# A change to a kernel

A Trainium2 kernel in raw Bass. Each change is traced through the code before it is run; then its result is given, and at the end why.

## The inputs

From the reference program:

~~~python
D_MODEL = 1024
BATCH = 1
SEQ = 512
DEPTH = 1
CHUNK = 64
Q_BLOCK = 128
POOL_WIDTH = D_MODEL // 2
POOL_WINDOWS = (2, 4, 8, 16)
N_POOL_GROUPS = len(POOL_WINDOWS)
POOL_GROUP = POOL_WIDTH // N_POOL_GROUPS
SB_HEAD_DIM = 64
SB_HEADS = (D_MODEL // 2) // SB_HEAD_DIM
SB_WIDTH = SB_HEADS * SB_HEAD_DIM
IN_WIDTH = POOL_WIDTH + 3 * SB_WIDTH
N_BRANCHES = 2
D_FF = 4 * D_MODEL
RMS_EPS = 1e-6
DEPTH_2 = 2
N_META = 16
N_A_LAYERS = DEPTH_2 // 2
N_B_LAYERS = DEPTH_2 - N_A_LAYERS
NORM_EPS = 1e-6
GDN_QK_HEADS = 8
GDN_V_HEADS = 16
GDN_DK = 128
GDN_DV = 128
GDN_CONV = 4
GDN_CHUNK = 64
GDN_QK_W = GDN_QK_HEADS * GDN_DK
GDN_V_W = GDN_V_HEADS * GDN_DV
GDN_CONV_W = 2 * GDN_QK_W + GDN_V_W
GDN_IN_W = GDN_CONV_W + GDN_V_W + 2 * GDN_V_HEADS
MLA_HEADS = 16
MLA_NOPE = 128
MLA_ROPE = 64
MLA_V = 128
MLA_Q_RANK = 256
MLA_KV_RANK = 128
MLA_QK = MLA_NOPE + MLA_ROPE
MLA_V_W = MLA_HEADS * MLA_V
MLA_IN_W = MLA_Q_RANK + MLA_V_W
ROPE_THETA = 10000.0
def setup_inputs(seed=0):
    out = dict(first_inputs(seed))
    for name, value in second_inputs(seed + 1).items():
        if name != "x":
            out[name + "_2"] = value
    return out
def setup_inputs(seed=0):
    import zlib
    import numpy as np
    out = dict(_drawn_inputs(seed))
    spreads = {}
    factors = {'pool_scale': 3.732,
     'b_gate': 8.0,
     'g_post_mix': 3.021,
     'g_pre_mlp': 3.278,
     'g_post_mlp': 3.426,
     'pre_norm_2': 2.696,
     'post_norm_2': 3.822,
     'gdn_out_norm_2': 5.064,
     'kv_norm_2': 5.725,
     'kv_latent_norm_2': 5.904,
     'mla_q_latent_norm_2': 8.0}
    for name, (base, spread) in spreads.items():
        noise = np.random.default_rng([zlib.crc32(name.encode()), seed]).standard_normal(out[name].shape)
        drawn = base * np.exp(spread * noise) if base else spread * noise
        out[name] = __import__('jax').numpy.asarray(drawn.astype(out[name].dtype))
    for name, factor in factors.items():
        out[name] = (out[name] * factor).astype(out[name].dtype)
    return out
~~~

## The kernel

This version passes the check below. Parts that the changes do not touch are left out, as marked.

~~~python
import concourse.bass as bass
import numpy as np
from concourse import mybir
from contextlib import ExitStack
F32 = mybir.dt.float32
FR = mybir.dt.float32r
BF16 = mybir.dt.bfloat16
ALU = mybir.AluOpType
ACT = mybir.ActivationFunctionType
AX = mybir.AxisListType
P = 128
D = 1024
KT = D // P
SEQ, META = 512, 16
T = META + SEQ
HALF = T // 2
PW = KT * P
RING = 4
AHEAD = 2
NG = 4
HG = 4
UNITS = tuple((2 * p + a, i) for p in range(2) for a, i in
              ((0, 0), (1, 2), (0, 1), (1, 3), (1, 0), (0, 2), (1, 1), (0, 3)))
CHUNKS = 5
# ... lines 25 to 31 left out
P_FF = P_OUT + 8
P_GDN = P_FF + 64
# ... lines 34 to 75 left out
def two(ap):
    return ap.rearrange("p (a b) -> p a b", a=2)
def build(nc, A, out):
    ctx = ExitStack()
    with ctx:
# ... lines 81 to 86 left out
        X = sb("x_res", KT * T)[:].rearrange("p (k t) -> p k t", k=KT)
# ... lines 88 to 114 left out
        HS = sb("h_split", 2 * KT * T, FR)[:].rearrange("p (h k t) -> p h k t", h=2, k=KT)
        sm_all = sb("sm", 6 * CHUNKS * (16 + HG))
        sm = sm_all[:, 0:6 * CHUNKS * 16].rearrange("p (a c n) -> p a c n", a=6, c=CHUNKS)
# ... lines 118 to 122 left out
        F = sb("work", 9408)
        with nc.sbuf_tensor("y_split", [P, 2 * KT * T], FR) as yt:
            Y = yt[:].rearrange("p (h k t) -> p h k t", h=2, k=KT)
        OV = sb("ov", 2 * KT * T)
# ... lines 127 to 132 left out
        PS = ctx.enter_context(nc.psum_tensor("ps", [P, 8, 512], F32))
        def acc2(b):
            return PS[:, b:b + 2, 0:HALF]
        def norm_scratch(t, base, n):
            v = [t[:, base + i * T:base + i * T + n] for i in range(6)]
            return dict(sq=v[0:2], sum=v[2], rs=v[3], tmp=v[4:6])
        N1 = norm_scratch(F, 6208, SEQ)
# ... lines 140 to 145 stand in the diff
        vt = vtf.rearrange("p (s c) -> p s c", s=4)
        aprob = F[:, 2048 + 8 * SEQ:2048 + 8 * SEQ + 1280]
        ABS, SPF = (ab0, ab1), (sp0, sp1)
        ge = (F[:, 8192:8704], F[:, 8704:9216])
# ... lines 150 to 168 left out
        acc1 = F[:, 0:4096].rearrange("p (k t) -> p k t", k=KT)
# ... lines 170 to 174 left out
        QKV = F[:, KT * T:2 * KT * T].rearrange("p (k t) -> p k t", k=KT)
# ... lines 176 to 209 left out
        QR = F[:, 8384:8384 + 2 * SEQ].rearrange("p (h t) -> p h t", h=2)
        rt = (F[:, 7392:7392 + T], F[:, 7920:7920 + T])
        rk = (F[:, 8448:8448 + T], wba_f[:, 0:T])
        qlat = tuple(v[:, 0:SEQ] for v in NK["tmp"])
        qsq = tuple(v[:, 0:SEQ] for v in NK["sq"])
# ... lines 215 to 223 stand in the diff
              OV[:, 912:1552].rearrange("p (c n) -> p c n", c=CHUNKS))
        rq = (OV[:, 528:1040], OV[:, 1040:1552])
        VT = OV[:, 1552:4112].rearrange("p (c n) -> p c n", c=CHUNKS)
# ... lines 227 to 236 left out
        def sem(name):
            if name not in sems:
                sems[name] = ctx.enter_context(nc.semaphore(name))
            return sems[name]
# ... lines 241 to 243 left out
        used = sem("panel_used")
        def mat(i, n=P):
            return mats[0:n, i, 0:n]
        def col(name, i=0, n=P):
            return cols[0:n, COL[name] + i:COL[name] + i + 1]
        def turn(p, i, length):
            return p if i is None else p + i * length
        def split_high(act, p, i=None, length=0):
            s = p % RING
            rounds = 16 * (p // RING + 1)
            act.wait_ge(landed[s], rounds if i is None else rounds + i * (16 * length // RING))
            if p >= RING:
                act.wait_ge(used, turn(p - RING + 1, i, length))
            act.activation(wsp[:, s, 0, :], raw[:, s, :], ACT.Copy).then_inc(hi_ready, 1)
# ... lines 258 to 266 left out
        def mm3t(pe, b, wh, wl, x, k, start, stop):
            for a in range(2):
                c = slice(a * HALF, (a + 1) * HALF)
                last = mm3(pe, PS[:, b + a, 0:HALF], wh, wl, x[:, 0, k, c], x[:, 1, k, c], start, stop)
            return last
# ... lines 272 to 275 left out
        def tile_512(pe, p, b, x, i=None, length=0, x_ready=None, signal=True):
            pe.wait_ge(lo_ready, turn(p + 1, i, length))
            for kt in range(KT):
                if x_ready is not None:
                    pe.wait_ge(*split_ready(x_ready, kt + 1))
                last = mm3(pe, PS[:, b, :], *panel(p, kt), x[:, 0, kt, META:T], x[:, 1, kt, META:T],
                           kt == 0, kt == KT - 1)
            last.then_inc(used, 1)
        def tile_T(pe, p, b, x, i=None, length=0, x_ready=None):
            pe.wait_ge(lo_ready, turn(p + 1, i, length))
            for kt in range(KT):
                if x_ready is not None:
                    pe.wait_ge(*split_ready(x_ready, kt + 1))
                last = mm3t(pe, b, *panel(p, kt), x, kt, kt == 0, kt == KT - 1)
            last.then_inc(used, 1)
        NORMS = ["n1", "nA", "n2", "nB", "n3", "nC", "n4", "nD"]
        SPLITS = ["n1", "n2", "n3", "n4", "n5"]
        SCALED = ["n1", "n3"]
# ... lines 294 to 299 stand in the diff
                   "norm_sum": (ON_DVE, KT - 2), "norm_mean": (ON_DVE, 1), "norm_branch": (ADDS, KT),
                   "norm_added": (ADDS, len(DVE_ADDS)), "norm_added_pool": (ADDS, len(POOL_ADDS)),
# ... lines 302 to 308 stand in the diff
        def split_ready(tag, k):
            return sem("norm_lo"), nth("norm_lo", tag, k)
        def added(tag, k):
            if k in POOL_ADDS:
                return sem("norm_added_pool"), nth("norm_added_pool", tag, POOL_ADDS.index(k) + 1)
            return sem("norm_added"), nth("norm_added", tag, DVE_ADDS.index(k) + 1)
        def squares_read(tag, k):
            if tag in ON_PE:
                return sem("norm_acc"), nth("norm_acc", tag, k + 1)
            return sem("norm_sum"), nth("norm_sum", tag, max(1, k))
        def norm_square(act, tag, src, N, kt, ready=None):
            if ready is not None:
                act.wait_ge(*ready(kt))
            if kt >= 2:
                act.wait_ge(*squares_read(tag, kt - 2))
            act.activation(N["sq"][kt % 2], src(kt), ACT.Square).then_inc(sem("norm_sq"), 1)
        def norm_squares(act, tag, src, N, ready=None):
            for kt in range(KT):
                norm_square(act, tag, src, N, kt, ready)
        def norm_sum_step(dve, tag, N, kt):
            dve.wait_ge(sem("norm_sq"), nth("norm_sq", tag, kt + 1))
# ... lines 330 to 336 left out
        def norm_mean(pe, tag, N, wide, b=4, m=MEAN_D):
            if tag in ON_PE:
                for kt in range(KT):
                    pe.wait_ge(sem("norm_sq"), nth("norm_sq", tag, kt + 1))
                    for a in range(2 if wide else 1):
                        w = HALF if wide else SEQ
                        last = pe.matmul(PS[:, b + a, 0:w], mat(m), N["sq"][kt % 2][:, a * w:(a + 1) * w],
                                         start=kt == 0, stop=kt == KT - 1)
                    last.then_inc(sem("norm_acc"), 1)
                return
            pe.wait_ge(*squares_read(tag, KT - 2))
            parts = ((b, slice(0, HALF)), (b + 1, slice(HALF, T))) if wide else ((b, slice(0, SEQ)),)
            for bank_, r in parts:
                pe.matmul(PS[:, bank_, 0:r.stop - r.start], mat(m), N["sum"][:, r], start=True, stop=False,
                          skip_group_check=True)
            pe.wait_ge(sem("norm_sq"), nth("norm_sq", tag, KT))
            for bank_, r in parts:
                last = pe.matmul(PS[:, bank_, 0:r.stop - r.start], mat(m), N["sq"][(KT - 1) % 2][:, r],
                                 start=False, stop=True, skip_group_check=True)
            last.then_inc(sem("norm_mean"), 1)
        def norm_rsqrt(act, tag, N, wide, b=4, to=None):
            if tag in ON_PE:
                act.wait_ge(*squares_read(tag, KT - 1))
            else:
                act.wait_ge(sem("norm_mean"), nth("norm_mean", tag, 1))
            src = acc2(b) if wide else PS[:, b, :]
            dst = two(N["rs"]) if wide else N["rs"]
            act.activation(dst, src, ACT.Ln, bias=col("eps")).then_inc(sem("norm_ln"), 1)
            act.wait_ge(sem("norm_ln"), nth("norm_ln", tag, 1))
            act.activation(N["rs"] if to is None else to, N["rs"], ACT.Exp, scale=-0.5).then_inc(sem("norm_rs"), 1)
        def norm_apply(dve, tag, src, gain, N, lo_at, need=None):
            dve.wait_ge(sem("norm_rs"), nth("norm_rs", need or tag, 1))
            for kt in range(KT + 1):
                if kt < KT:
                    if kt >= 2:
                        dve.wait_ge(*split_ready(tag, kt - 1))
                    dve.scalar_tensor_tensor(out=N["tmp"][kt % 2], in0=src(kt), scalar=col(gain, kt),
                                             in1=N["rs"], op0=ALU.mult, op1=ALU.mult)\
                       .then_inc(sem("norm_scaled"), 1)
                if kt:
                    dve.wait_ge(sem("norm_hi"), nth("norm_hi", tag, kt))
                    dve.tensor_tensor(lo_at(1, kt - 1), N["tmp"][(kt - 1) % 2],
                                      lo_at(0, kt - 1).bitcast(F32), ALU.subtract)\
                       .then_inc(sem("norm_lo"), 1)
        def norm_high(act, tag, N, at):
# ... lines 382 to 388 stand in the diff
                    dve.wait_ge(*added(tag, kt - 2))
                dve.scalar_tensor_tensor(out=N["tmp"][kt % 2], in0=src(kt), scalar=col(gain, kt),
                                         in1=rs, op0=ALU.mult, op1=ALU.mult)\
                   .then_inc(sem("norm_branch"), 1)
                if kt in DVE_ADDS:
# ... lines 394 to 399 stand in the diff
                act.wait_ge(*ready)
            act.activation(dst, src, ACT.Copy, scale=col(gain, kt)).then_inc(sem("norm_hi"), 1)
        def gained_low(dve, tag, kt, dst, src, gain, hi):
            dve.wait_ge(sem("norm_hi"), nth("norm_hi", tag, kt + 1))
            dve.scalar_tensor_tensor(out=dst, in0=src, scalar=col(gain, kt), in1=hi.bitcast(F32),
                                     op0=ALU.mult, op1=ALU.subtract).then_inc(sem("norm_lo"), 1)
        def norm_add_odd(pool, tag, N, c):
            for kt in POOL_ADDS:
# ... lines 408 to 413 stand in the diff
        def nth_conv(g, t):
            return gst(g, 12, 16 + t + 1)
        def nth_z(g, t):
# ... lines 417 to 458 left out
            return sem("norm_sq"), nth("norm_sq", "nD", KT * h + k + 1)
# ... lines 460 to 462 left out
            return sem("norm_mean"), nth("norm_mean", "nD", h + 1)
# ... lines 464 to 466 left out
            return sem("norm_branch"), nth("norm_branch", "nD", KT * h + k + 1)
        def tail_done(h, k):
            if k in POOL_ADDS:
                return sem("norm_added_pool"), nth("norm_added_pool", "nD", len(POOL_ADDS) * h + POOL_ADDS.index(k) + 1)
# ... lines 471 to 481 left out
            return sem("norm_sq"), nth("norm_sq", "nA", j + 1 if j < MIX_WHOLE else j + 4 * h + 1)
# ... lines 483 to 485 left out
            return sem("norm_mean"), nth("norm_mean", "nA", h + 1)
        def mix_root(name, h):
            return sem(name), nth(name, "nA", h + 1)
        def mix_branch(h, k):
            return sem("norm_branch"), nth("norm_branch", "nA", KT * h + k + 1)
        def mix_added(h, k):
            if k in POOL_ADDS:
                return sem("norm_added_pool"), nth("norm_added_pool", "nA", len(POOL_ADDS) * h + POOL_ADDS.index(k) + 1)
            return sem("norm_added"), nth("norm_added", "nA", len(DVE_ADDS) * h + DVE_ADDS.index(k) + 1)
        def mix_high(h, k):
            return sem("norm_hi"), nth("norm_hi", "n2", KT * h + k + 1)
        def mix_low(h, k):
            return sem("norm_lo"), nth("norm_lo", "n2", KT * h + k + 1)
        block = ctx.enter_context(nc.Block())
        @block.sync
        def _(sp):
# ... lines 502 to 514 left out
            def refill(p, i=None, length=0):
                sp.wait_ge(lo_ready, turn(p + 1, i, length))
                src = A["w"][p + RING] if i is None else \
                    A["w"][bass.ds(i * length + (p + RING), 1)].rearrange("a p n -> p (a n)")
                sp.dma_start(raw[:, p % RING, :], src).then_inc(landed[p % RING], 16)
# ... lines 520 to 522 left out
            def gdn_group(g, first):
                def weights(j):
                    refill(turn(*gdn_panel(j, g)))
                def m_out(c):
                    sp.wait_ge(sem("g_m1"), gst(g, CHUNKS, ORDER.index(c) + 1))
                    if not first:
                        sp.wait_ge(sem("lanes_moved"), gst(g, ROWS_IN, 0))
                    sp.dma_start(m_home[HG * (c - 1):HG * c, 0:P * P].rearrange("h (p n) -> p h n", p=P), M[c])\
                      .then_inc(sem("lanes_moved"), 16)
                def decays_in(g):
                    for c in range(LATER):
                        sp.dma_start(GR[32 * c:32 * c + 2, g % 2, :].bitcast(F32).rearrange("a (h t) -> a h t", h=HG),
                                     g_home[:, 32 * c + HG * g:32 * c + HG * g + HG, :])\
                          .then_inc(sem("rows_moved"), 16)
# ... lines 537 to 543 stand in the diff
                    decays_in(0)
                for j in range(2, 6):
                    weights(j)
# ... lines 547 to 551 left out
                sp.wait_ge(sem("lanes_moved"), gst(g, ROWS_IN, M_OUT))
                if not first:
                    sp.wait_ge(sem("g_t16"), gst(g, LATER, 0))
# ... lines 555 to 557 left out
                if g < NG - 1:
                    sp.wait_ge(sem("g_gr2"), gst(g, LATER, 0))
                    decays_in(g + 1)
                sp.wait_ge(sem("g_lane"), gst(g, LANE_OPS, LANE_OPS))
                sp.dma_start(w_home[0], lane_w).then_inc(sem("lanes_moved"), 16)
                sp.dma_start(w_home[1], lane_wt).then_inc(sem("lanes_moved"), 16)
                sp.wait_ge(sem("lanes_moved"), gst(g, ROWS_IN, W_OUT))
# ... lines 565 to 583 left out
        def _(pool):
# ... lines 585 to 593 left out
                    pool.tensor_tensor(X[:, k, c], X[:, k, c], N1["tmp"][1][:, MIX_HALVES[h]], ALU.add)\
                        .then_inc(sem("norm_added_pool"), 1)
# ... lines 596 to 608 left out
            def gdn_group(g, first):
# ... lines 610 to 613 left out
                def eliminate(k):
                    n = BLK - 1 - k
                    tmp = lane_tmp[:, 0:n * k].rearrange("p (i j) -> p i j", j=k)
# ... lines 617 to 691 left out
                    pool.tensor_tensor(X[:, k, real(r)], X[:, k, real(r)], N2r["tmp"][1][:, r], ALU.add)\
                        .then_inc(sem("norm_added_pool"), 1)
        @block.scalar
        def _(act):
# ... lines 696 to 809 left out
                act.activation(N1["sq"][j % 2][:, r], mixf[:, j, r], ACT.Square).then_inc(sem("norm_sq"), 1)
# ... lines 811 to 816 left out
                act.activation(N1["rs"][:, r], N1["rs"][:, r], ACT.Exp, scale=-0.5).then_inc(sem("norm_rs"), 1)
# ... lines 818 to 821 left out
                   .then_inc(sem("norm_hi"), 1)
# ... lines 823 to 852 left out
            def square_ff(m):
                norm_square(act, "nB", lambda k: acc1[:, k, :], N1, m, lambda k: (sem("ff_add"), 8 + 24 + k + 1))
            def ff_round(r, last=False, first=False):
                for m in range(8):
# ... lines 857 to 867 left out
                    act.activation(Y[:, 0, m, REAL], relu2[b], ACT.Copy).then_inc(sem("ff_hi"), 1)
# ... lines 869 to 873 left out
            with act.Fori(1, 3) as r:
                ff_round(r)
            ff_round(3, last=True)
# ... lines 877 to 898 stand in the diff
                act.activation(decay_split[:, 0, :], PS[:, 7, 0:P], ACT.Copy).then_inc(sem("ba_act"), 1)
            def decay_sums():
# ... lines 901 to 910 stand in the diff
                    act.wait_ge(*added("nB", k))
                act.dma_start(x_home, X).then_inc(sem("x_moved"), 16)
            def gdn_group(g, first):
                def split_ahead(j):
                    p, i, length = gdn_panel(j, g)
                    split_high(act, p + AHEAD, i, length)
                def bank(b, w, parts=P):
                    return PS[0:parts, b, :].rearrange("p (h n) -> p h n", h=HG)[:, :, 0:w]
                def conv_exp(t):
                    act.wait_ge(sem("g_conv"), gst(g, 8, t + 1))
                    if t >= 2:
                        act.wait_ge(sem("g_act"), gst(g, 8, t - 1))
                    act.activation(ee[t % 2], cv[t % 2][:, 0:T], ACT.Exp, scale=-1.0).then_inc(sem("sig_exp"), 1)
                def lnexp(t):
                    sigmoid(act, nth_conv(g, t), ee[t % 2], ee[t % 2])
                def l2_square(t):
# ... lines 927 to 929 left out
                    act.activation(l2s[t % 2], QKV[:, t, :], ACT.Square).then_inc(sem("l2_sq"), 1)
                def l2_rsqrt(t):
# ... lines 932 to 935 left out
                    act.activation(two(l2r[t % 2]), acc2(6), ACT.Ln, bias=col("eps")).then_inc(sem("l2_ln"), 1)
                    act.wait_ge(sem("l2_ln"), c)
                    act.activation(l2r[t % 2], l2r[t % 2], ACT.Exp, scale=-0.5).then_inc(sem("l2_rs"), 1)
                def decays(c):
# ... lines 940 to 944 left out
                    for h in range(HG):
                        act.activation(e[:, h, :], PS[0:n, DECAY_BANK[c], h * P:h * P + n], ACT.Abs,
                                       scale=1.0 if c else -1.0,
                                       bias=smg[0:n, 2, c, h:h + 1]).then_inc(sem("g_eabs"), 1)
                    act.wait_ge(sem("g_eabs"), gst(g, CHUNKS * HG, (k + 1) * HG))
                    act.activation(e, e, ACT.Exp, scale=-1.0).then_inc(sem("g_e"), 1)
                def level_0():
# ... lines 952 to 962 stand in the diff
                    lnexp(0)
                    decay_rest()
                    park()
# ... lines 966 to 974 left out
                    lnexp(2)
                    split_ahead(3)
                    l2_rsqrt(1)
# ... lines 978 to 983 stand in the diff
                    lnexp(0)
                    split_ahead(1)
                    l2_square(0)
# ... lines 987 to 1018 left out
                for s, (l, c) in enumerate(STEPS):
# ... lines 1020 to 1027 left out
                    src = PS[:, s % 2, :].rearrange("p (h n) -> p h n", h=HG)
# ... lines 1029 to 1116 left out
            act.activation(NK["sq"][0], rt[1], ACT.Square).then_inc(sem("lat_act"), 1)
# ... lines 1118 to 1126 left out
            act.activation(gate_rs, NK["rs"][:, META:T], ACT.Copy).then_inc(sem("lat_act"), 1)
# ... lines 1128 to 1138 left out
            def mla_group(g, first):
                last_panel = MLA_FIRST if first else 12
                def split_ahead(j):
                    if j < last_panel:
                        p, i, length = mla_panel(j, g)
                        split_high(act, p + AHEAD, i, length)
# ... lines 1145 to 1209 left out
                act.activation(N2r["sq"][k % 2][:, r], accT[:, k, real(r)], ACT.Square).then_inc(sem("norm_sq"), 1)
# ... lines 1211 to 1213 left out
                act.activation(N2r["rs"][:, r], PS[:, 0, r], ACT.Ln, bias=col("eps")).then_inc(sem("norm_ln"), 1)
                act.wait_ge(*tail_root("norm_ln", h))
                act.activation(tail_rs(h), N2r["rs"][:, r], ACT.Exp, scale=-0.5).then_inc(sem("norm_rs"), 1)
# ... lines 1217 to 1224 left out
        def _(dve):
# ... lines 1226 to 1250 left out
            def pool_front(g):
                steps = g * (g + 1) // 2
                dve.wait_ge(sem("proj_ev"), g + 1)
                src, w = pa, 1
                for k in range(g + 1):
# ... lines 1256 to 1261 left out
                    src, w = dst, 2 * w
# ... lines 1263 to 1349 left out
                dve.tensor_tensor(total, N1["sq"][0][:, r] if j == 1 else total, N1["sq"][j % 2][:, r], ALU.add)\
# ... lines 1351 to 1356 left out
                dve.scalar_tensor_tensor(out=N1["tmp"][k % 2][:, r], in0=mixf[:, k, r], scalar=col("g_post_mix", k),
                                         in1=N1["rs"][:, r], op0=ALU.mult, op1=ALU.mult)\
                   .then_inc(sem("norm_branch"), 1)
                if k in DVE_ADDS:
                    dve.wait_ge(*mix_branch(h, k))
                    dve.tensor_tensor(X[:, k, c], X[:, k, c], N1["tmp"][k % 2][:, r], ALU.add)\
# ... lines 1363 to 1368 left out
                   .then_inc(sem("norm_lo"), 1)
# ... lines 1370 to 1403 left out
            dve.wait_ge(sem("norm_rs"), nth("norm_rs", "n2", 1))
            dve.wait_ge(sem("acc_zero"), 1)
            def ff_round(r, last=False):
                for m in range(8):
                    b, c = m % 2, gst(r, 8, m + 1)
                    dve.wait_ge(used, turn(P_FF + m + 1, r, 16))
                    if m >= 2:
                        dve.wait_ge(sem("ff_sq"), gst(r, 8, m - 1))
                    dve.scalar_tensor_tensor(out=relu[b], in0=PS[:, m % 4, :], scalar=0.0, in1=N1["rs"],
                                             op0=ALU.max, op1=ALU.mult).then_inc(sem("ff_relu"), 1)
# ... lines 1414 to 1416 left out
                for m in range(8):
                    dve.wait_ge(used, turn(P_FF + 8 + m + 1, r, 16))
                    dve.wait_ge(sem("ff_add"), gst(r, 8, m + 1))
                    dve.tensor_tensor(acc1[:, m, :], acc1[:, m, :], PS[:, m % 4, :], ALU.add)\
                       .then_inc(sem("ff_add"), 1)
                    if last and m >= 2:
                        norm_sum_step(dve, "nB", N1, m - 1)
# ... lines 1424 to 1462 stand in the diff
                def tile_used(j):
                    p, i, length = gdn_panel(j, g)
                    dve.wait_ge(used, turn(p + 1, i, length))
                def group_rows():
                    dve.tensor_copy(smg[:, :, :, :].rearrange("p a c n -> p (a c) n"),
                                    sm[:, :, :, bass.ds(4 * g, 4)].rearrange("p a c n -> p (a c) n"))\
                       .then_inc(sem("g_smg"), 1)
                def group_taps():
                    dve.tensor_copy(cwg[:, :], conv_w[:, bass.ds(32 * g, 32)]).then_inc(sem("g_smg"), 1)
                def taps(t):
# ... lines 1473 to 1479 stand in the diff
                        k = 3 - late
                        shifted = two(y[:, late:late + T])
                        dve.wait_ge(sem("g_taps"), gst(g, 24, 3 * t + late))
                        dve.scalar_tensor_tensor(out=shifted, in0=x, scalar=cwg[:, 4 * t + k:4 * t + k + 1],
                                                 in1=shifted, op0=ALU.mult, op1=ALU.add)\
                           .then_inc(sem("g_taps") if late < 3 else sem("g_conv"), 1)
# ... lines 1486 to 1515 left out
                def attend(c):
                    n = tokens(c)[1]
                    k = ORDER.index(c)
                    src = PS[0:META, 4, 2 * P:4 * P].rearrange("p (h n) -> p h n", h=2)[:, :, 0:META] \
# ... lines 1520 to 1523 left out
                    dve.tensor_tensor(a, pairs(src, n, n), a, ALU.mult).then_inc(sem("g_at"), 1)
# ... lines 1525 to 1533 left out
                       .then_inc(sem("g_u16"), 1)
                def copy_z(t):
                    tile_used(8 + t)
                    dve.tensor_copy(two(zrow[t]), acc2((0, 2, 6, 6)[t])).then_inc(sem("z_copy"), 1)
# ... lines 1538 to 1551 stand in the diff
                    dve.wait_ge(sem("g_smg"), gst(g, 2, 2))
                    taps(0)
                    conv_clamp(0)
# ... lines 1555 to 1751 left out
            dve.wait_ge(sem("norm_rs"), nth("norm_rs", "nC", 1))
# ... lines 1753 to 1755 left out
                dve.scalar_tensor_tensor(out=NK["tmp"][k % 2], in0=accT[:, k, :], scalar=col("post_norm_0", k),
                                         in1=NK["rs"], op0=ALU.mult, op1=ALU.mult)\
                   .then_inc(sem("norm_branch"), 1)
                if k in DVE_ADDS:
                    dve.wait_ge(sem("x_in1" if k > 1 else "x_in0"), 32)
                    dve.wait_ge(sem("norm_branch"), nth("norm_branch", "nC", k + 1))
                    dve.tensor_tensor(X[:, k, :], X[:, k, :], NK["tmp"][k % 2], ALU.add).then_inc(sem("norm_added"), 1)
# ... lines 1763 to 1771 left out
            dve.wait_ge(sem("norm_rs"), nth("norm_rs", "n4", 1))
            dve.tensor_tensor(two(rt[1]), acc2(0), two(NK["rs"]), ALU.mult).then_inc(sem("lat_dve"), 1)
# ... lines 1774 to 1783 left out
            dve.tensor_tensor(krope, rk[0], NK["rs"], ALU.mult).then_inc(sem("lat_dve"), 1)
            def scaled_latent(t):
                dve.wait_ge(used, P_KV + 2 + t + 1)
                dve.tensor_tensor(qlat[t], PS[:, 6 + t, :], NK["rs"][:, META:T], ALU.mult).then_inc(sem("lat_dve"), 1)
# ... lines 1788 to 1807 left out
            def mla_group(g, first):
# ... lines 1809 to 1849 left out
                for u in range(17):
# ... lines 1851 to 1877 left out
                    if u:
# ... lines 1879 to 1883 left out
                        if b:
                            src, dst = PS[:, 2, 0:P * (i + 1)], PT[1][:, 1:i + 2, :]
                        else:
                            src, dst = PS[:, 0, 0:P * (i + 2)], PT[0][:, 0:i + 2, :]
# ... lines 1888 to 1907 left out
                dve.tensor_tensor(total, N2r["sq"][0][:, r] if k == 1 else total, N2r["sq"][k % 2][:, r],
                                  ALU.add).then_inc(sem("norm_sum"), 1)
            def tail_norm(h, k):
                r = TAIL_HALVES[h]
                c, tmp = real(r), N2r["tmp"][k % 2][:, r]
# ... lines 1913 to 1917 left out
                   .then_inc(sem("norm_branch"), 1)
# ... lines 1919 to 1937 left out
        def _(pe):
# ... lines 1939 to 2073 left out
                          skip_group_check=True).then_inc(sem("norm_mean"), 1)
# ... lines 2075 to 2112 left out
            def ff_round(r, last=False, first=False):
# ... lines 2114 to 2116 left out
                else:
                    pe.wait_ge(lo_ready, turn(P_FF + 2, r, 16))
                    for kt in range(KT):
                        for m in range(2):
                            last_ = mm3(pe, PS[:, m, :], *panel(P_FF + m, kt), HS[:, 0, kt, REAL],
                                        HS[:, 1, kt, REAL], kt == 0, kt == KT - 1)
                            if kt == KT - 1:
                                last_.then_inc(used, 1)
# ... lines 2125 to 2131 left out
                for m in range(8):
# ... lines 2133 to 2135 left out
                    for kt in range(KT):
                        if m == 0:
                            pe.wait_ge(sem("ff_lo"), gst(r, 8, kt + 1))
                        last = mm3(pe, PS[:, m % 4, :], *panel(P_FF + 8 + m, kt), Y[:, 0, kt, REAL], Y[:, 1, kt, REAL],
                                   kt == 0, kt == KT - 1)
                    last.then_inc(used, 1)
            ff_round(0, first=True)
            with pe.Fori(1, 3) as r:
# ... lines 2144 to 2158 stand in the diff
                        last = pe.matmul(gcp[:, cs, a, :], mats[0:n, m, :], sm[0:n, 1, cs, :], start=True, stop=True)
                last.then_inc(sem("ba_pe"), 1)
                for c in range(1, CHUNKS):
                    last = pe.matmul(PS[32 * (c - 1):32 * (c - 1) + 16, 7, 0:P], sm[:, 1, c, :], mat(TRI_U),
                                     start=True, stop=True)
                last.then_inc(sem("ba_pe"), 1)
            def gdn_group(g, first):
                def ready(j):
                    p, i, length = gdn_panel(j, g)
                    pe.wait_ge(lo_ready, turn(p + 1, i, length))
                def part(j, kt):
                    return panel(gdn_panel(j, g)[0], kt)
                def project(j, b, k0=0, k1=KT):
                    if k0 == 0:
                        ready(j)
                    for kt in range(k0, k1):
                        last = mm3t(pe, b, *part(j, kt), HS, kt, kt == 0, kt == KT - 1)
                    if k1 == KT:
                        last.then_inc(used, 1)
# ... lines 2178 to 2203 left out
                def level_0():
                    n = META
                    pe.wait_ge(sem("g_t0"), gst(g, 1, 1))
                    carry_wait(pe, n)
                    for h in range(HG):
# ... lines 2209 to 2239 stand in the diff
                    l2_sum(1)
                    pe.wait_ge(sem("g_conv"), 3)
                    project(4, 0, 0, 4)
# ... lines 2243 to 2266 left out
                    pe.wait_ge(sem("g_conv"), gst(g, 8, 1))
# ... lines 2268 to 2270 left out
                    pe.wait_ge(sem("g_conv"), gst(g, 8, 2))
# ... lines 2272 to 2274 left out
                    pe.wait_ge(sem("g_conv"), gst(g, 8, 3))
# ... lines 2276 to 2285 left out
                pe.wait_ge(sem("g_conv"), gst(g, 8, 4))
                project(5, 2)
                l2_sum(3)
                pe.wait_ge(sem("g_conv"), gst(g, 8, 5))
                project(6, 0)
                pe.wait_ge(sem("g_conv"), gst(g, 8, 6))
# ... lines 2292 to 2299 left out
                pe.wait_ge(sem("g_conv"), gst(g, 8, 7))
# ... lines 2301 to 2304 left out
                pe.wait_ge(sem("g_conv"), gst(g, 8, 8))
# ... lines 2306 to 2526 left out
            pe.wait_ge(sem("norm_rs"), nth("norm_rs", "nC", 1))
# ... lines 2528 to 2533 left out
                pe.wait_ge(sem("norm_sq"), nth("norm_sq", "n4", kt + 1))
# ... lines 2535 to 2537 left out
                last.then_inc(sem("norm_acc"), 1)
# ... lines 2539 to 2552 left out
            def mla_group(g, first):
# ... lines 2554 to 2556 left out
                def part(j, kt):
                    return panel(mla_panel(j, g)[0], kt)
# ... lines 2559 to 2704 left out
                          skip_group_check=True).then_inc(sem("norm_mean"), 1)
# ... lines 2706 to 2801 left out
def kernel(**inputs):
# ... lines 2803 to 2806 left out
    A = {k[3:]: nc.dram_tensor(k, v.shape, mybir.dt.from_np(v.dtype), kind="ExternalInput").ap()
# ... lines 2808 to 2813 left out
~~~

## The check

Each version is built for the chip and then run in the instruction-level simulator with its race detector on. The run must end, and the outputs must be finite and agree with the reference within bounds. A version can fail by a data race, a semaphore race, a deadlock, NaN or inf, wrong values, a read of memory that it has not written, or a refusal by the build. The simulator fills memory that was never written with NaN and refuses most reads of bytes that still belong to an earlier tile.

## Change 1, to the kernel above

~~~diff
--- before.py
+++ after.py
@@ -140,6 +140,7 @@
         N2 = norm_scratch(OV, 0, T)
         N2r = norm_scratch(OV, 0, SEQ)
         NK = norm_scratch(F, 4224, T)
+        N3 = dict(sq=(F[:, 4224:4752], F[:, 4752:5280]), rs=F[:, 6864:7392], tmp=(F[:, 7392:7920], F[:, 7920:8448]))
         gates = F[:, 0:8192].rearrange("p (m t) -> p m t", m=16)
         att = F[:, 2048:8192].rearrange("p (m t) -> p m t", t=SEQ)
         qf, kf, vf, vtf, ab0, ab1, sp0, sp1 = (att[:, i, :] for i in range(8))
@@ -215,9 +216,9 @@
         qrs = NK["sum"][:, 0:SEQ]
         ckv = AUX[:, 0:2 * T].rearrange("p (h t) -> p h t", h=2)
         cq = AUX[:, 2 * T:2 * T + 4 * SEQ].rearrange("p (h k t) -> p h k t", h=2, k=2)
-        ba_e = OV[:, 3200:3440].rearrange("p (a c n) -> p a c n", a=3, c=CHUNKS)
-        al_e = OV[:, 3440:3456]
-        ba_f = OV[:, 3456:3456 + T]
+        ba_e = F[:, 8976:9216].rearrange("p (a c n) -> p a c n", a=3, c=CHUNKS)
+        al_e = F[:, 9216:9232]
+        ba_f = F[:, 8448:8448 + T]
         spare = mats_all
         PR = (spare[:, 1792:1792 + 272], OV[:, 0:T])
         PT = (OV[:, 528:912].rearrange("p (c n) -> p c n", c=3),
@@ -294,6 +295,7 @@
         ADDS = ["nA", "nB", "nC", "nD"]
         ON_PE = ["n3", "n4"]
         ON_DVE = ["n1", "nA", "n2", "nB", "nC", "nD"]
+        ROOTED = (0, 1)
         POOL_ADDS = (3, 5, 7)
         DVE_ADDS = (0, 1, 2, 4, 6)
         COUNTED = {"norm_sq": (NORMS, KT), "norm_ln": (NORMS, 1), "norm_rs": (NORMS, 1), "norm_acc": (ON_PE, KT),
@@ -302,7 +304,8 @@
                    "norm_hi": (SPLITS, KT), "norm_lo": (SPLITS, KT), "norm_scaled": (SCALED, KT)}
         MORE = {("norm_sq", "nA"): 4, ("norm_sum", "nA"): 3, ("norm_mean", "nA"): 1, ("norm_ln", "nA"): 1,
                 ("norm_rs", "nA"): 1, ("norm_branch", "nA"): KT, ("norm_added", "nA"): len(DVE_ADDS),
-                ("norm_added_pool", "nA"): len(POOL_ADDS), ("norm_hi", "n2"): KT, ("norm_lo", "n2"): KT}
+                ("norm_added_pool", "nA"): len(POOL_ADDS), ("norm_hi", "n2"): KT, ("norm_lo", "n2"): KT,
+                ("norm_hi", "n3"): KT, ("norm_lo", "n3"): KT, ("norm_branch", "nB"): len(ROOTED)}
         def nth(name, tag, k):
             tags, per = COUNTED[name]
             return sum(per + MORE.get((name, t), 0) for t in tags[:tags.index(tag)]) + k
@@ -382,7 +385,7 @@
             for kt in range(KT):
                 act.wait_ge(sem("norm_scaled"), nth("norm_scaled", tag, kt + 1))
                 act.activation(at(0, kt), N["tmp"][kt % 2], ACT.Copy).then_inc(sem("norm_hi"), 1)
-        def norm_add(dve, tag, src, gain, N, c, rs):
+        def norm_add(dve, tag, src, gain, N, c, rs, after=None):
             dve.wait_ge(sem("norm_rs"), nth("norm_rs", tag, 1))
             for kt in range(KT):
                 if kt >= 2:
@@ -394,6 +397,11 @@
                     dve.wait_ge(sem("norm_branch"), nth("norm_branch", tag, kt + 1))
                     dve.tensor_tensor(X[:, kt, c], X[:, kt, c], N["tmp"][kt % 2], ALU.add)\
                        .then_inc(sem("norm_added"), 1)
+                if after is not None and kt >= 2:
+                    after(kt - 2)
+            if after is not None:
+                after(KT - 2)
+                after(KT - 1)
             dve.wait_ge(*added(tag, KT - 1))
         def gained_high(act, tag, kt, dst, src, gain, ready=None):
             if ready is not None:
@@ -408,6 +416,10 @@
                 pool.wait_ge(sem("norm_branch"), nth("norm_branch", tag, kt + 1))
                 pool.tensor_tensor(X[:, kt, c], X[:, kt, c], N["tmp"][1], ALU.add)\
                     .then_inc(sem("norm_added_pool"), 1)
+        def whole_ready(k):
+            return split_ready("n3", KT + k + 1)
+        def rooted(t):
+            return sem("norm_branch"), nth("norm_branch", "nB", KT + t + 1)
         REAL, ALL = slice(META, T), slice(0, T)
         def hs(c):
             return lambda part, kt: HS[:, part, kt, c]
@@ -537,7 +549,7 @@
                 weights(0)
                 weights(1)
                 if first:
-                    sp.wait_ge(sem("ba_dve"), 7)
+                    sp.wait_ge(sem("ba_dve"), 8)
                     sp.dma_start(g_home.rearrange("a p t -> p a t"), decay_split.bitcast(F32))\
                       .then_inc(sem("rows_moved"), 16)
                     sp.wait_ge(sem("rows_moved"), 16)
@@ -877,22 +889,25 @@
             square_ff(7)
             norm_rsqrt(act, "nB", N1, False, to=PS[:, 7, :])
             act.wait_ge(sem("late_in"), 64)
-            norm_squares(act, "n3", lambda k: X[:, k, :], N2, ready=lambda k: added("nB", k))
-            norm_rsqrt(act, "n3", N2, True)
-            norm_high(act, "n3", N2, hs(ALL))
-            def gates_front():
-                act.wait_ge(sem("ba_pe"), 1)
-                act.activation(two(ba_f[0:32, :]), PS[0:32, 6:8, 0:HALF], ACT.Copy).then_inc(sem("ba_act"), 1)
+            for k in range(KT):
+                norm_square(act, "n3", lambda k: X[:, k, :], N3, k, lambda k: added("nB", k))
+                gained_high(act, "n3", k, Y[:, 0, k, :], X[:, k, :], "pre_norm_0")
+                if k in (2, 4):
+                    split_high(act, P_GDN + AHEAD + k // 2 - 1)
+            norm_rsqrt(act, "n3", N3, True)
+            def high_whole(k):
+                act.wait_ge(sem("norm_scaled"), nth("norm_scaled", "n3", k + 1))
+                act.activation(HS[:, 0, k, :], N3["tmp"][k % 2], ACT.Copy).then_inc(sem("norm_hi"), 1)
             def gates_middle():
                 act.wait_ge(sem("ba_pe"), 2)
                 act.activation(ba_e[:, 0, :, :], PS[:, 6, 0:160].rearrange("p (c n) -> p c n", c=CHUNKS)[:, :, 0:16],
                                ACT.Exp, scale=-1.0).then_inc(sem("ba_act"), 1)
                 act.activation(al_e, rows_ab[:, 0:16], ACT.Exp).then_inc(sem("ba_act"), 1)
-                act.wait_ge(sem("ba_dve"), 1)
+                act.wait_ge(sem("ba_dve"), 2)
                 act.activation(ba_e[:, 2, :, :], ba_e[:, 1, :, :], ACT.Abs).then_inc(sem("ba_act"), 1)
+                act.wait_ge(sem("ba_act"), 3)
+                act.activation(ba_e[:, 2, :, :], ba_e[:, 2, :, :], ACT.Exp, scale=-1.0).then_inc(sem("ba_act"), 1)
                 act.wait_ge(sem("ba_act"), 4)
-                act.activation(ba_e[:, 2, :, :], ba_e[:, 2, :, :], ACT.Exp, scale=-1.0).then_inc(sem("ba_act"), 1)
-                act.wait_ge(sem("ba_act"), 5)
                 act.activation(ba_e[:, 2, :, :], ba_e[:, 2, :, :], ACT.Ln, bias=1.0).then_inc(sem("ba_act"), 1)
             def decay_high():
                 act.wait_ge(sem("ba_pe"), 4)
@@ -901,10 +916,10 @@
                 gcp = PS[:, 6, 0:160].rearrange("p (c a n) -> p c a n", c=CHUNKS, a=2)
                 act.activation(sm[:, 2, :, :], gcp[:, :, 0, :], ACT.Copy).then_inc(sem("ba_act"), 1)
                 act.activation(sm[:, 5, :, :], gcp[:, :, 1, :], ACT.Exp).then_inc(sem("ba_act"), 1)
-                act.wait_ge(sem("ba_act"), 9)
+                act.wait_ge(sem("ba_act"), 8)
                 act.activation(sm[:, 3, :, :], sm[:, 2, :, :], ACT.Exp).then_inc(sem("ba_act"), 1)
             def decay_rest():
-                act.wait_ge(sem("ba_dve"), 8)
+                act.wait_ge(sem("ba_dve"), 9)
                 act.activation(sm[:, 4, :, :], sm[:, 4, :, :], ACT.Exp).then_inc(sem("ba_act"), 1)
             def park():
                 for k in range(KT):
@@ -952,11 +967,11 @@
                     act.wait_ge(sem("g_u0ps"), gst(g, 1, 1))
                     act.wait_ge(sem("g_act"), gst(g, 8, 8))
                     act.activation(U[0][0:META, :, 0:META], bank(4, META, META), ACT.Copy).then_inc(sem("g_u0"), 1)
-                split_ahead(0)
                 if first:
-                    gates_front()
-                    split_ahead(1)
-                    gates_middle()
+                    for k in range(KT):
+                        high_whole(k)
+                        if k == 5:
+                            gates_middle()
                     conv_exp(0)
                     decay_high()
                     decay_sums()
@@ -978,6 +993,7 @@
                     decays(3)
                     decays(4)
                 else:
+                    split_ahead(0)
                     decays(1)
                     decays(2)
                     conv_exp(0)
@@ -1424,39 +1440,59 @@
             with dve.Fori(0, 3) as r:
                 ff_round(r)
             ff_round(3, last=True)
-            norm_add(dve, "nB", lambda k: acc1[:, k, :], "g_post_mlp", N1, REAL, PS[:, 7, :])
             dve.wait_ge(sem("late_in"), 64)
             dve.memset(tiny[:, 8:9], 0.0).then_inc(sem("g_add"), 8)
-            norm_apply(dve, "n3", lambda k: X[:, k, :], "pre_norm_0", N2, hs(ALL))
+            def low_plain(k):
+                gained_low(dve, "n3", k, Y[:, 1, k, :], X[:, k, :], "pre_norm_0", Y[:, 0, k, :])
+            norm_add(dve, "nB", lambda k: acc1[:, k, :], "g_post_mlp", N1, REAL, PS[:, 7, :], low_plain)
+            def scaled_whole(k):
+                dve.wait_ge(sem("norm_rs"), nth("norm_rs", "n3", 1))
+                if k >= 2:
+                    dve.wait_ge(*whole_ready(k - 2))
+                dve.scalar_tensor_tensor(out=N3["tmp"][k % 2], in0=X[:, k, :], scalar=col("pre_norm_0", k),
+                                         in1=N3["rs"], op0=ALU.mult, op1=ALU.mult).then_inc(sem("norm_scaled"), 1)
+            def low_whole(k):
+                dve.wait_ge(sem("norm_hi"), nth("norm_hi", "n3", KT + k + 1))
+                dve.tensor_tensor(HS[:, 1, k, :], N3["tmp"][k % 2], HS[:, 0, k, :].bitcast(F32), ALU.subtract)\
+                   .then_inc(sem("norm_lo"), 1)
+            def rows_rooted():
+                dve.wait_ge(sem("ba_pe"), 1)
+                dve.tensor_tensor(two(ba_f[0:32, :]), PS[0:32, 6:8, 0:HALF], two(N3["rs"][0:32, :]), ALU.mult)\
+                   .then_inc(sem("ba_dve"), 1)
+            def tile_rooted(t):
+                dve.wait_ge(used, P_GDN + t + 1)
+                dve.tensor_tensor(two(QKV[:, t, :]), acc2(2 * t), two(N3["rs"]), ALU.mult)\
+                   .then_inc(sem("norm_branch"), 1)
             def gates_front():
                 ba = PS[:, 6, 0:160].rearrange("p (c n) -> p c n", c=CHUNKS)
-                dve.wait_ge(sem("ba_act"), 2)
+                dve.wait_ge(sem("ba_act"), 1)
                 dt_row = rows_ab[:, 16:32].unsqueeze(1).to_broadcast([P, CHUNKS, 16])
                 dve.tensor_tensor(ba_e[:, 1, :, :], ba[:, :, 16:32], dt_row, ALU.add).then_inc(sem("ba_dve"), 1)
                 dve.tensor_scalar(ba_e[:, 0, :, :], ba_e[:, 0, :, :], 1.0, None, ALU.add).then_inc(sem("ba_dve"), 1)
+                dve.wait_ge(sem("ba_dve"), 3)
+                dve.reciprocal(sm[:, 0, :, :], ba_e[:, 0, :, :]).then_inc(sem("ba_dve"), 1)
+            def gates_end():
+                dve.wait_ge(sem("ba_act"), 5)
                 dve.wait_ge(sem("ba_dve"), 2)
-                dve.reciprocal(sm[:, 0, :, :], ba_e[:, 0, :, :]).then_inc(sem("ba_dve"), 1)
-                dve.wait_ge(sem("ba_act"), 6)
-                dve.wait_ge(sem("ba_dve"), 1)
                 dve.scalar_tensor_tensor(out=ba_e[:, 1, :, :], in0=ba_e[:, 1, :, :], scalar=0.0,
                                          in1=ba_e[:, 2, :, :], op0=ALU.max, op1=ALU.add).then_inc(sem("ba_dve"), 1)
-                dve.wait_ge(sem("ba_dve"), 4)
-                dve.wait_ge(sem("ba_act"), 3)
+                dve.wait_ge(sem("ba_dve"), 5)
+                dve.wait_ge(sem("ba_act"), 2)
                 dve.tensor_tensor(ba_e[:, 1, :, :], ba_e[:, 1, :, :],
                                   al_e.unsqueeze(1).to_broadcast([P, CHUNKS, 16]), ALU.mult)\
                    .then_inc(sem("ba_dve"), 1)
-                dve.wait_ge(sem("ba_dve"), 5)
+                dve.wait_ge(sem("ba_dve"), 6)
                 dve.tensor_scalar(sm[:, 1, :, :], ba_e[:, 1, :, :], -1.0, None, ALU.mult).then_inc(sem("ba_dve"), 1)
             def decay_low():
-                dve.wait_ge(sem("ba_act"), 7)
+                dve.wait_ge(sem("ba_act"), 6)
                 dve.tensor_tensor(decay_split[:, 1, :], PS[:, 7, 0:P], decay_split[:, 0, :].bitcast(F32),
                                   ALU.subtract).then_inc(sem("ba_dve"), 1)
             def decay_rest():
                 gcp = PS[:, 6, 0:160].rearrange("p (c a n) -> p c a n", c=CHUNKS, a=2)
-                dve.wait_ge(sem("ba_act"), 9)
+                dve.wait_ge(sem("ba_act"), 8)
                 dve.tensor_tensor(sm[:, 4, :, :], gcp[:, :, 1, :], sm[:, 2, :, :], ALU.subtract)\
                    .then_inc(sem("ba_dve"), 1)
-                dve.wait_ge(sem("ba_act"), 10)
+                dve.wait_ge(sem("ba_act"), 9)
                 dve.tensor_tensor(sm[:, 3, :, :], sm[:, 3, :, :], sm[:, 0, :, :], ALU.mult).then_inc(sem("ba_dve"), 1)
             dve.wait_ge(sem("acc_zero"), 2)
             def gdn_group(g, first):
@@ -1473,7 +1509,11 @@
                     x, y = acc2(2 * (t % 2)), cv[t % 2]
                     if t >= 2:
                         dve.wait_ge(sem("g_act"), gst(g, 8, t - 1))
-                    tile_used(t)
+                    if first and t in ROOTED:
+                        x = two(QKV[:, t, :])
+                        dve.wait_ge(*rooted(t))
+                    else:
+                        tile_used(t)
                     dve.tensor_scalar(two(y[:, 0:T]), x, cwg[:, 4 * t + 3:4 * t + 4], None, ALU.mult)\
                        .then_inc(sem("g_taps"), 1)
                     for late in range(1, 4):
@@ -1538,14 +1578,27 @@
                 group_taps()
                 if first:
                     dve.wait_ge(sem("g_smg"), 1)
+                    scaled_whole(0)
+                    scaled_whole(1)
+                    for k in range(2, KT):
+                        low_whole(k - 2)
+                        scaled_whole(k)
+                        if k == 3:
+                            rows_rooted()
+                        if k == 5:
+                            gates_front()
+                            tile_rooted(0)
+                    low_whole(KT - 2)
+                    low_whole(KT - 1)
+                    gates_end()
                     taps(0)
-                    gates_front()
+                    tile_rooted(1)
                     conv_clamp(0)
                     decay_low()
                     decay_rest()
                     gated(0)
-                    dve.wait_ge(sem("ba_dve"), 9)
-                    dve.wait_ge(sem("ba_act"), 11)
+                    dve.wait_ge(sem("ba_dve"), 10)
+                    dve.wait_ge(sem("ba_act"), 10)
                     group_rows()
                 else:
                     group_rows()
@@ -2144,15 +2197,14 @@
                 ff_round(r)
             ff_round(3, last=True)
             norm_mean(pe, "nB", N1, False)
-            norm_mean(pe, "n3", N2, True)
             def gates_turned():
-                pe.wait_ge(sem("ba_act"), 1)
+                pe.wait_ge(sem("ba_dve"), 1)
                 for c in range(CHUNKS):
                     o = tokens(c)[0]
                     last = pe.transpose(PS[:, 6, 32 * c:32 * c + 32], ba_f[0:32, o:o + P], mat(IDENT, 32))
                 last.then_inc(sem("ba_pe"), 1)
             def decay_sums():
-                pe.wait_ge(sem("ba_dve"), 6)
+                pe.wait_ge(sem("ba_dve"), 7)
                 gcp = PS[:, 6, 0:160].rearrange("p (c a n) -> p c a n", c=CHUNKS, a=2)
                 for n, cs in ((META, slice(0, 1)), (P, slice(1, CHUNKS))):
                     for a, m in enumerate((TRI_U, ONES)):
@@ -2209,31 +2261,52 @@
                         last = pe.transpose(quads(4, h, n, n), TN[0][0:n, h, 0:n], mat(IDENT, n))
                     last.then_inc(sem("g_u0ps"), 1)
                 if first:
+                    def square_sum(kt):
+                        pe.wait_ge(sem("norm_sq"), nth("norm_sq", "n3", kt + 1))
+                        for a in range(2):
+                            last = pe.matmul(PS[:, 4 + a, 0:HALF], mat(MEAN_D),
+                                             N3["sq"][kt % 2][:, a * HALF:(a + 1) * HALF],
+                                             start=kt == 0, stop=kt == KT - 1)
+                        last.then_inc(sem("norm_acc"), 1)
+                    def plain(j, kt):
+                        pe.wait_ge(*split_ready("n3", kt + 1))
+                        last = mm3t(pe, 2 * j, *part(j, kt), Y, kt, kt == 0, kt == KT - 1)
+                        if kt == KT - 1:
+                            last.then_inc(used, 1)
                     ready(0)
+                    ready(1)
+                    for kt in range(KT):
+                        square_sum(kt)
+                        if kt % 2:
+                            plain(0, kt // 2)
+                            plain(1, kt // 2)
                     for kt in range(KT):
                         pe.wait_ge(*split_ready("n3", kt + 1))
                         w = [wba_all[:, half * 256 + 32 * kt:half * 256 + 32 * kt + P] for half in range(2)]
-                        last = mm3t(pe, 6, *w, HS, kt, kt == 0, kt == KT - 1)
-                        if kt == KT - 1:
-                            last.then_inc(sem("ba_pe"), 1)
-                        last = mm3t(pe, 0, *part(0, kt), HS, kt, kt == 0, kt == KT - 1)
+                        last = mm3t(pe, 6, *w, Y, kt, kt == 0, kt == KT - 1)
+                    last.then_inc(sem("ba_pe"), 1)
+                    for kt in range(4, KT):
+                        plain(0, kt)
+                    gates_turned()
+                    for kt in range(4, KT):
+                        plain(1, kt)
+                    pe.wait_ge(*rooted(0))
+                    ready(2)
+                    for kt in range(KT):
+                        pe.wait_ge(*whole_ready(kt))
+                        last = mm3t(pe, 0, *part(2, kt), HS, kt, kt == 0, kt == KT - 1)
+                        if kt == 2:
+                            decay_sums()
                     last.then_inc(used, 1)
-                    project(1, 2, 0, 3)
-                    gates_turned()
-                    project(1, 2, 3, 6)
-                    decay_sums()
-                    project(1, 2, 6)
-                    pe.wait_ge(sem("g_conv"), 1)
-                    project(2, 0)
+                    pe.wait_ge(*rooted(1))
+                    project(3, 2, 0, 4)
                     pe.wait_ge(sem("rows_moved"), 16 + 64)
-                    pe.wait_ge(sem("ba_act"), 11)
-                    pe.wait_ge(sem("ba_dve"), 9)
+                    pe.wait_ge(sem("ba_act"), 10)
+                    pe.wait_ge(sem("ba_dve"), 10)
                     decay_rows(6, 1).then_inc(sem("g_gr"), 1)
                     decay_rows(7, 2).then_inc(sem("g_gr"), 1)
                     decay_rows(4, 3).then_inc(sem("g_gr"), 1)
                     decay_rows(5, 4).then_inc(sem("g_gr"), 1)
-                    pe.wait_ge(sem("g_conv"), 2)
-                    project(3, 2, 0, 4)
                     pe.wait_ge(sem("g_eabs"), 2 * HG)
                     l2_sum(0)
                     project(3, 2, 4)
~~~

### Trace

1. The hunks in order.
- N3 is added in F: sq 4224:4752 and 4752:5280, rs 6864:7392, tmp 7392:7920 and 7920:8448.
- `ba_f` moves from OV to F 8448:8976, `ba_e` to F 8976:9216, `al_e` to F 9216:9232.
- ROOTED is added. MORE gains 8 for `norm_hi` and `norm_lo` at n3, and 2 for `norm_branch` at nB.
- `norm_add` gains `after`. `whole_ready` and `rooted` are added.
- The SP wait on `ba_dve` goes from 7 to 8.
- ScalarE writes x·gain highs into Y, splits two panels early, and takes the root into N3. The `gates_front` copy goes, and `ba_act` thresholds drop by one.
- VectorE gets `low_plain`, `scaled_whole`, `low_whole`, `rows_rooted` and `tile_rooted`. `ba_dve` thresholds rise by one.
- `taps` reads QKV for tiles 0 and 1.
- TensorE uses Y for panels 0 and 1 and the gates, and HS from panel 2. Banks 0 to 7 are touched.

2. Counters. `norm_hi` at n3 now spans 16: eight from `gained_high` (nth kt+1), eight from `high_whole`. `low_whole` waits nth KT+k+1, which is the second eight. `norm_lo` has the same split, with `whole_ready` at 8+k+1. Tags n4 and later shift through `nth`. `norm_branch` at nB gives eight from `norm_add` plus two from `tile_rooted`; `rooted(0)` is the 9th, `rooted(1)` the 10th. nC starts after ten. `norm_scaled`, `norm_sq` and `norm_acc` stay at eight for n3.

3. `ba_dve`: rows 1, dt add 2, plus one 3, reciprocal 4, max/add 5, mult 6, negate 7, `decay_low` 8, difference 9, product 10. `decay_sums` on TensorE waits 7, SP waits 8, ScalarE `decay_rest` waits 9, the rows wait 10: each is the right producer. `ba_act`: Exp 1, `al_e` 2, Abs 3, Exp 4, Ln 5, high 6, copy 7, Exp 8, sm[3] 9, `decay_rest` 10. VectorE's 1, 5, 2, 6, 8, 9, 10 all match.

4. Can the nB add loop jam against TensorE? At kt=2 VectorE runs `low_plain(0)`, which needs the high of tile 0. ScalarE gives that after `added("nB", 0)`. TensorE after `square_sum(1)` waits for `plain(.,0)`, hence `norm_lo` 1. ScalarE's square 4 needs `norm_acc` 3, so `square_sum(2)`, so that `low_plain(0)`: already possible. Middle trip: `low_plain(4)` at kt=6 needs high 4, so `square_sum(2)`. End: square 7 needs `square_sum(5)`, behind `plain(.,1)` and `low_plain(1)`, issued at kt=3. No cycle.

5. Can the whole-normalised loop jam? VectorE at k=3 runs `rows_rooted`, waiting `ba_pe` 1. TensorE's gate product needs `norm_lo` 8, all issued before. At k=5 `scaled_whole(5)` precedes `gates_front`. ScalarE runs `gates_middle` after `high_whole(5)`, whose input was just issued, and its `ba_pe` 2 comes from transposes waiting only `ba_dve` 1. Its `ba_dve` 2 needs only `ba_act` 1, which it gave itself. `tile_rooted(0)` needs panel 0 used, before the transposes. The loop then runs to `low_whole(7)`, and `gates_end` gives 7. TensorE reaches `decay_sums` at kt=2 of panel 2, waiting 7; VectorE needs nothing later from TensorE for that. Closed.

6. Panels. ScalarE splits P_GDN+2 at k=2 and P_GDN+3 at k=4. Their `used` waits are P_GDN-1 and P_GDN, both met by the feed-forward. `ready(2)` and `ready(3)` rest on these. `used` goes P_GDN+1 after `plain(0,7)`, +2 after `plain(1,7)`, +3 after panel 2, in the order `tile_rooted` assumes.

7. PSUM. Bank 7 holds the nB root, read by `norm_add`. The gate product writes banks 6 and 7 only after `square_sum(7)`, hence after `added("nB", 7)` and the last branch. The transposes overwrite bank 6 after `ba_dve` 1. `decay_sums` overwrites it after `ba_dve` 7, which follows both readers. Panel 2 enters banks 0 and 1 after `rooted(0)`, panel 3 banks 2 and 3 after `rooted(1)`: these replace the removed `g_conv` 1 and 2 waits. Sums in 4 and 5, plain products in 0 to 3 and gates in 6 and 7 share no bank, so no start clears another group's bits, as the Trainium skill's PSUM page describes them.

8. F reuse. N1 sits at sq 6208 and 6736, sum 7264, rs 7792, tmp 8320:8832 and 8848:9360. N3 rs overlaps N1 sq[1] and sum, both read before `norm_mean` of nB. N3 tmp[1] overlaps N1 tmp[0], whose last reader is the add of tile 6; ScalarE's square 6 waits on that and `norm_rs` of n3 follows. `ba_f` and `ba_e` overlap N1 tmp[1], last read by GpSimd's tile 7, which square 7 waits on. All ordered.

9. QKV[:,0] and QKV[:,1] are exactly N3 sq[0] and sq[1]. `tile_rooted` writes them after `norm_rs` of n3, hence after every `norm_acc`. N3 rs is QKV[:,5] and tmp is QKV 6 and 7; their later owners come after `tile_rooted(1)`.

10. Does Y share memory with OV? `with nc.sbuf_tensor("y_split"...)` closes before `OV = sb("ov", 2 * KT * T)` of equal size, so very likely yes. That explains moving N2's role and `ba_*` into F. Who else writes OV while Y is live, through `plain(1, 7)`? `taps(0)` writes cv[0] with no wait on panel 1, and something signals `acc_zero` 2. The addresses of cv and of the zeroed accumulator are in lines left out. If either lay in OV there could be a race. The printed lines do not show it.

11. Operands. `rows_rooted` and `tile_rooted` take one PSUM input and one SBUF input from partition 0, legal for VectorE by the PSUM page of the Trainium skill. `tmp` and HS start at partition 0. `gained_low` reads highs after `norm_hi`. The root multiplies per token, so scaling after a product over channels gives the same value, and gates get it through `rows_rooted`. The `late_in` wait is earlier on VectorE; ScalarE already held it, and its loads are not printed.

12. Weighing: counters, waits, banks and F lifetimes agree. The riskiest new access is Y as a live operand over OV; the relocation of `ba_e`, `al_e` and `ba_f` and the new N3 close its printed part, and the hidden cv and accumulator addresses stay the open risk. The forecast is a pass, with a data race as the alternative.

Verdict before the run: it passes the check (chance of passing: 66 in 100).

### Result

The version passed the check.

## Why change 1 passed

A near version deadlocked:

~~~text
DeadlockException: Deadlock detected!
simulate(): machine quiescent with 34 timeline(s) still parked — deadlock:
  core 0 I-11025: parked on SemWait { wait: SyncWait { sync_type: semaphore, id: 124, ant_name: Some("norm_branch"), wait_mode: sem_ge_imm, wait_value: Some(25), wait_reg: None }, receive_overhead_ns: 12 }
  core 0 I-120: parked on SemWait { wait: SyncWait { sync_type: semaphore, id: 114, ant_name: Some("ba_dve"), wait_mode: sem_ge_imm, wait_value: Some(8), wait_reg: None }, receive_overhead_ns: 0 }
[cut]
~~~

From that version to this one:

~~~diff
--- before.py
+++ after.py
@@ -971,5 +971,6 @@
                     for k in range(KT):
                         high_whole(k)
-                    gates_middle()
+                        if k == 5:
+                            gates_middle()
                     conv_exp(0)
                     decay_high()
~~~

The easiest place to break is the handshake between ScalarE and VectorE while the normalised tiles are made. At k=5 VectorE issues `scaled_whole(5)`, then `gates_front()`, whose first wait is `ba_act` 1. That increment is the first in ScalarE's `gates_middle()`. ScalarE runs it at `if k == 5:`, right after `high_whole(5)`, which needs only `scaled_whole(5)`, already issued. So both queues go on.

In the near version `gates_middle()` came after all eight `high_whole` calls. `high_whole(6)` waits for the seventh `norm_scaled`, from `scaled_whole(6)`; VectorE issues that at k=6, behind `gates_front()`, which waits for `ba_act` 1, behind `high_whole(7)` on ScalarE. That is a cycle, and the rule comes from the code: each engine's program order and these waits.

The printed part of the message fits, but it is cut and does not show the two queues of the cycle. `norm_branch` 25 is `rooted(0)`: 16 for nA, 8 for nB, plus 1. Its `tile_rooted(0)` stands behind `gates_front()`, so TensorE is likely the parked engine. `ba_dve` 8 is SP's wait for `decay_low`, later still on VectorE. Both are downstream victims.

On a chip. No chip run of this version is shown, and a pass in the simulator leaves that open.

The trace in hindsight. The forecast was right. Step 5 decided it: it placed `gates_middle` after `high_whole(5)` with its input "just issued", which is exactly what the near version lacked. Recounted: `ba_act` 1 to 10, `ba_dve` 1 to 10, `rooted(0)` as the ninth of nB, the QKV and N3 addresses. Step 10 left open whether cv or the zeroed accumulator lies in the bytes of Y, and step 9's "later owners" rest on left-out lines; the pass settles that the simulator met no race there, while the addresses stay unprinted.

To carry over. When work is interleaved between two in-order queues, check that each queue reaches the increment the other waits for before it needs anything the other issues after that wait; one loop position decides it.
